# A change to a kernel

A Trainium2 kernel in raw Bass. Each change is traced through the code before it is run; then its result is given, and at the end why.

## The inputs

From the reference program:

~~~python
D_MODEL = 2048
BATCH = 1
SEQ = 256
DEPTH = 1
HEAD_DIM = 128
NSA_HEADS = 8
NSA_KV_HEADS = 2
CMP_LEN = 32
CMP_STRIDE = 16
CMP_HIDDEN = 2 * HEAD_DIM
SEL_BLOCK = 64
SEL_TOP_N = 16
NSA_WINDOW = 512
NSA_Q_CHUNK = 64
SWA_HEADS = 8
SWA_KV_HEADS = 2
SWA_WINDOW = 128
MOBA_HEADS = 8
MOBA_KV_HEADS = 2
MOBA_BLOCK = 256
MOBA_TOP_K = 3
MOBA_Q_CHUNK = 16
BAND_BLOCK = 128
N_BUCKETS = 32
BUCKET_MAX_DIST = 128
TOTAL_HEADS = NSA_HEADS + SWA_HEADS + MOBA_HEADS
N_BRANCHES = 3
MIX_WIDTH = NSA_HEADS * HEAD_DIM
D_FF = 4 * D_MODEL
RMS_EPS = 1e-6
NEG_INF = -1e30
FORCE_SCORE = 1e30
TINY = 1e-30
SPLIT_POINTS = tuple(int(v) for v in np.cumsum(SPLIT_SIZES)[:-1])
D_IN = sum(SPLIT_SIZES)
DEPTH_2 = 2
CHUNK = 64
Q_BLOCK = 128
NORM_EPS = 1e-6
A_HEADS = 8
A_HEAD_DIM = 128
IDX_HEADS = 16
IDX_DIM = 64
TOPK_MAX = 256
POOL_WINDOWS = (2, 4, 8, 16)
POOL_GROUP = 256
POOL_WIDTH = POOL_GROUP * len(POOL_WINDOWS)
C_HEADS = 8
Q_LORA = 512
KV_LORA = 256
QK_NOPE = 128
QK_ROPE = 64
def setup_inputs(seed=0):
    out = dict(first_inputs(seed))
    for name, value in second_inputs(seed + 1).items():
        if name != "x":
            out[name + "_2"] = value
    return out
def setup_inputs(seed=0):
    import zlib
    import numpy as np
    out = dict(_drawn_inputs(seed))
    spreads = {}
    factors = {'swa_sinks': 4.01,
     'norm_mix': 3.519,
     'q_norm_g_2': 8.0,
     'kv_norm_g_2': 4.335,
     'lru_ba_2': 200.0,
     'lru_bx_2': 153.408,
     'lru_conv_b_2': 64.0,
     'lru_wa_2': 35.768,
     'lru_lambda_2': 26.432,
     'lru_conv_w_2': 8.0,
     'lru_wx_2': 8.0}
    for name, (base, spread) in spreads.items():
        noise = np.random.default_rng([zlib.crc32(name.encode()), seed]).standard_normal(out[name].shape)
        drawn = base * np.exp(spread * noise) if base else spread * noise
        out[name] = jnp.asarray(drawn.astype(out[name].dtype))
    for name, factor in factors.items():
        out[name] = (out[name] * factor).astype(out[name].dtype)
    return out
~~~

## The kernel

This version passes the check below. Parts that the changes do not touch are left out, as marked.

~~~python
from contextlib import ExitStack
import numpy as np
import concourse.bass as bass
from concourse import mybir
F32 = mybir.dt.float32
F32R = mybir.dt.float32r
I32 = mybir.dt.int32
ALU = mybir.AluOpType
ACT = mybir.ActivationFunctionType
AX = mybir.AxisListType.X
P = 128
TOK = 256
D = 2048
# ... lines 14 to 19 left out
SPLIT = 4
# ... lines 21 to 23 left out
BW = 512
NCH = 8
BIAS_ROWS = 32
BIAS_IN = 16 * 2 * (P // BIAS_ROWS)
HEADS, KV = 8, 2
HD = 128
# ... lines 30 to 85 left out
def build_program(nc, d):
    with ExitStack() as ctx:
        def sb(name, shape, dt=F32):
            return ctx.enter_context(nc.sbuf_tensor(name, shape, dt))
        def sem(name):
            return ctx.enter_context(nc.semaphore(name))
        xres = sb("xres", [P, 2, D])
# ... lines 93 to 96 left out
        l_both = sb("l_both", [P, KT, 2 * TOK], F32R)
        lh = (l_both[:, :, 0:TOK], l_both[:, :, TOK:2 * TOK])
# ... lines 99 to 104 left out
        ident = sb("ident_sb", [P, P])
# ... lines 106 to 112 left out
        main = sb("main", [P, 11136])
        ps = ctx.enter_context(nc.psum_tensor("ps", [P, 8, 512], F32))
        scr = nc.dram_tensor("bias_rows", [24, BIAS_ROWS, 384], F32, kind="Internal").ap()
        def view(tensor, off, *dims):
            n = int(np.prod(dims))
            v = tensor[:, off:off + n]
            if len(dims) == 2:
                v = v.rearrange("p (a b) -> p a b", a=dims[0])
            if len(dims) == 3:
                v = v.rearrange("p (a b c) -> p a b c", a=dims[0], b=dims[1])
            return v
        raw_in = [sem(f"raw_in{i}") for i in range(RING)]
        hi_done, lo_done, chunk_used = sem("hi_done"), sem("lo_done"), sem("chunk_used")
        acc_free = sem("acc_free")
        rows_ready = sem("rows_ready")
        tp_done, thi_done, lhs_ready = sem("tp_done"), sem("thi_done"), sem("lhs_ready")
        cleared = sem("cleared")
        thi_half, lhs_half = sem("thi_half"), sem("lhs_half")
# ... lines 131 to 136 stand in the diff
        cmp_sum = sem("cmp_sum")
        merged = sem("merged")
        dve_seq, squares_done, pool_seq = sem("dve_seq"), sem("squares_done"), sem("pool_seq")
        stat_v, stat_a = sem("stat_v"), sem("stat_a")
        tt_done, half_out, x_rows, xt_pe, xt_hi, xt_lo, norm_v = [sem(n) for n in (
            "tt_done", "half_out", "x_rows", "xt_pe", "xt_hi", "xt_lo", "norm_v")]
        post_v, post_a, next_v, next_a = [sem(n) for n in ("post_v", "post_a", "next_v", "next_a")]
        at_t, at_qk, at_s, at_l, at_mx, at_e, at_r, at_p = [sem("at_" + n) for n in ("t", "qk", "s", "l", "mx", "e", "r", "p")]
        at_pt, at_ptc, at_pv, at_pvg, at_ohi, at_o = [sem("at_" + n) for n in ("pt", "ptc", "pv", "pvg", "ohi", "o")]
        out_st = sem("out_st")
        pool_pe, pool_dve, pool_act, lru_pe, conv_ready = [sem(n) for n in ("pool_pe", "pool_dve", "pool_act", "lru_pe", "conv_ready")]
        sp_v, sp_a = sem("sp_v"), sem("sp_a")
        ix_rows, ix_t, ix_q, ix_s, ix_r, ix_d = [sem("ix_" + n) for n in ("rows", "t", "q", "s", "r", "d")]
        conv_a, conv_m, hid_hi, hid_ready = [sem(n) for n in ("conv_a", "conv_m", "hid_hi", "hid_ready")]
        aux_in, lru_v, lru_a, rope_v, rope_a = [sem(n) for n in ("aux_in", "lru_v", "lru_a", "rope_v", "rope_a")]
        mlp_a, mlp_hi, mlp_lo = sem("mlp_a"), sem("mlp_hi"), sem("mlp_lo")
        rb_v, rb_pe, rb_a, z_a, z_v, conv_z, conv_d = [sem(n) for n in ("rb_v", "rb_pe", "rb_a", "z_a", "z_v", "conv_z", "conv_d")]
        row0_pe, row0_free = [sem(n) for n in ("row0_pe", "row0_free")]
# ... lines 155 to 166 left out
        tp4 = ps[:, 4:6, :].rearrange("p a (b c) -> p (a b) c", b=2)
# ... lines 168 to 195 left out
        gwide = late[:, 0:D]
# ... lines 197 to 217 left out
        def load_block(sp, q, w, row0, col, width=BW, nch=NCH, k0=0, kt=2):
            for c in range(nch):
                rows = w[row0 + P * kt * c:row0 + P * kt * (c + 1), :]
# ... lines 221 to 224 left out
        def split_hi(act, q, ks):
            for k in ks:
# ... lines 227 to 232 left out
                nc.scalar.activation(w_hi[:, k % RING, 0:n], raw[:, k % RING, 0:n], ACT.Copy).then_inc(hi_done, 1)
# ... lines 234 to 258 left out
        def mm_half(pe, q, k, lhs, kts, out, tt, first, last, w=BW):
# ... lines 260 to 331 left out
        def turn(pe, t, rows, ready, n=4, tp=None):
# ... lines 333 to 366 left out
        def gains(name, layer=0):
            a = PACK[name] + 16 * layer
            return pk[:, a:a + 16]
# ... lines 370 to 398 left out
        def bank(T, kind, n):
# ... lines 400 to 402 left out
        def pe_attend(pe, us, n0, e0, g0, T, between=None):
# ... lines 404 to 450 left out
        def act_attend(act, us, n0, e0, g0, T, between=None):
            ends = [j for j, u in enumerate(us) if u.last]
            for i in range(len(us) + out_lag(T)):
# ... lines 454 to 476 left out
                if 0 <= j < len(us) and us[j].last:
                    u, g = us[j], g0 + ends.index(j)
                    act.wait_ge(at_pv, n0 + j + 1)
                    nc.scalar.activation(u.out[0], ps[:, bank(T, "bo", g), 0:TOK], ACT.Copy).then_inc(at_ohi, 1)
        def dve_attend(dve, us, n0, g0, T, chain, between=None, ahead=None):
            ends = [j for j, u in enumerate(us) if u.last]
            for i in range(len(us) + out_lag(T)):
# ... lines 484 to 519 left out
                if 0 <= j < len(us):
# ... lines 521 to 525 left out
                    nc.vector.tensor_copy(T["pt"][n % 2][0:kk, 0:w], ps[0:kk, bank(T, "bp", n), 0:w]).then_inc(at_ptc, 1)
# ... lines 527 to 544 left out
        parts_d = [view(main, a, 2, BW) for a in (3072, 8272, 9296)]
        PAD = 16
        pu, pa, pb = [view(late, 1088 * j, 4, PAD + TOK) for j in range(3)]
        pu1, pb1 = [view(m_rows[:, j], 0, 4, PAD + TOK) for j in range(2)]
        pool_out = ps[:, 6:8, :].rearrange("p a (b c) -> p (a b) c", b=2)
        inv_head = view(late, 3264, 4, PAD)
        score = late[:, 2944:3328]
        relu_h = [late[:, 3328 + 384 * j:3712 + 384 * j] for j in range(2)]
        sel_mask, lim = main[:, 4176:4560], main[:, 4560:4944]
        ki2, kiT = view(main, 10400, 2, P), main[:, 10656:10912]
        wi_s, top1, top0 = main[:, 10912:10944], main[:, 10944:10952], main[:, 10952:10960]
        macc = view(main, 0, 2, D)
        hid2 = view(main, 4096, 2, BW)
        z4 = view(main, 4096, 4, TOK)
        tp_first = ps[:, 2:4, :].rearrange("p a (b c) -> p (a b) c", b=2)
# ... lines 560 to 565 stand in the diff
        junk = [late[:, 2944 + BW * j:2944 + BW * (j + 1)] for j in range(2)]
        zc = view(main, 0, 2, CD_X)
        zx, zy = view(main, 1664, 2, 1024), view(main, 0, 2, BW)
        rr, ii = view(main, 1664, 8, TOK), view(main, 3712, 8, TOK)
        xin, xc = view(main, 5760, 8, 3 + TOK), view(main, 7832, 8, TOK)
        mul = view(main, 5760, 8, TOK)
        decay_a, gy = view(late, 0, 8, TOK), (view(late, 2048, 4, TOK), view(main, 3712, 4, TOK))
        zq, zkv = m_rows[:, :, 0:1536], l_rows[:, :, 1536:3584]
        parts_m = [macc[:, :, BW * b:BW * (b + 1)] for b in (1, 2, 3)]
        qrow, kr2, krT = m_rows[:, :, 3584:4096].rearrange("p t (h c) -> p t h c", h=8), view(cst, 0, 2, P), main[:, 10112:10368]
        krT = (krT, cst[:, 2 * P:4 * P])
        qrT = view(late, 3072, 4, TOK)
# ... lines 578 to 593 left out
        O2, O4, O6 = 2, 4, 6
        Q_AB, Q_ABO, Q_F0, Q_CD, Q_CDO, Q_F1 = 68, 79, 83, 107, 114, 118
        U_AB, U_ABO, U_F0, U_CD, U_CDO, U_F1 = 72, 83, 90, 114, 127, 134
# ... lines 597 to 600 left out
        ud = [Unit([zab[:, tt, HD * h:HD * (h + 1)] for tt in range(2)], [zab[:, tt, 1024 + HD * h:1024 + HD * (h + 1)] for tt in range(2)],
# ... lines 602 to 604 left out
        um = [Unit([zq[:, tt, 192 * h:192 * h + HD] for tt in range(2)], [zkv[:, tt, 256 * h:256 * h + HD] for tt in range(2)],
                   [zkv[:, tt, 256 * h + HD:256 * h + 2 * HD] for tt in range(2)], cmask2, (mh[0][:, h, :], mh[1][:, h, :]),
                   TD["qk"][h % 2][:, 0:TOK], TD["qk"][h % 2][:, TOK:2 * TOK], scale=SM_MLA,
                   rope=(qrT[:, h // 2, :], krT[h % 2]))
              for h in range(HEADS)]
        HALVES = [t + b for t in (0, T_O, T_X1) for b in range(4)] + [T_CD]
# ... lines 611 to 616 stand in the diff
        AB_BLOCKS += [(BW * j, BW) for j in range(6)]
        AB_POOL = 5
        CD_BLOCKS = ((0, 512), (512, 320), (832, 512), (1344, 512), (1856, 512), (2368, 512))
        CD_W, CD_QU, CD_Y1, CD_KU, CD_END = [O2 + n for n in (40, 42, 48, 56, 60)]
# ... lines 621 to 624 left out
        for b, plan in ((2, BOTH), (3, BOTH), (4, LAST)):
            s0 = sum(n is None for n, _ in A_ORDER)
# ... lines 627 to 636 left out
        AMID_A, AMID_B, AMID_C = (4, 1, 32), (36, 1, 48), (4, 2, 28)
        OUT_ORDER = [(b, 1) for b in (1, 2, 3)] + [(0, 1), (0, 0)] + [(b, 0) for b in (1, 2, 3)]
        OUT_PARTS, OUT_ENDS = 12, (20, 24, 28, 32)
        AMID_OUT = (0, 1, OUT_PARTS)
        R_M, R_AB, R_CD = 6, 11, 14
# ... lines 642 to 647 left out
        def _(sp):
# ... lines 649 to 655 left out
            sp.dma_start(ident[:], d["ident"]).then_inc(ident_in, 16)
            sp.dma_start(xres[:, :, 0:2 * P], x_cols(0, 2 * P)).then_inc(x_half, 16)
            sp.dma_start(pk[:, a:n], d["pack"][:, a:n]).then_inc(head_in, 16)
            sp.dma_start(raw[:, 0, 0:w], wi[0:P, c:c + w]).then_inc(w_first, 16)
            sp.dma_start(raw[:, 0, w:2 * w], wi[P:2 * P, c:c + w]).then_inc(raw_in[0], 16)
            sp.dma_start(xres[:, :, 2 * P:BW], x_cols(2 * P, BW)).then_inc(x_in[0], 16)
            sp.dma_start(raw[:, 1, 0:w], wi[2 * P:3 * P, c:c + w]).then_inc(w_second, 16)
            sp.dma_start(raw[:, 1, w:2 * w], wi[3 * P:4 * P, c:c + w]).then_inc(raw_in[1], 16)
            sp.dma_start(xres[:, :, BW:BW + 2 * P], x_cols(BW, BW + 2 * P)).then_inc(x_third, 16)
            load_block(sp, 0, wi, 4 * P, c, width=w, nch=1, k0=2)
            sp.dma_start(xres[:, :, BW + 2 * P:2 * BW], x_cols(BW + 2 * P, 2 * BW)).then_inc(x_in[1], 16)
# ... lines 667 to 672 left out
            for k in range(NCH, len(A_ORDER)):
                b, c = A_ORDER[k]
                if b is None:
                    rows = d["cmp_w1"][c // NCH][4 * P * (c % NCH):4 * P * (c % NCH + 1), :]
# ... lines 677 to 736 left out
            for tt in range(2):
                for h in range(2):
                    sp.wait_ge(x_rows, 24 + 4 * tt + 2 * h + 2)
                    sp.dma_start(d["out"][P * tt:P * (tt + 1), 2 * BW * h:2 * BW * (h + 1)],
                                 xres[:, tt, 2 * BW * h:2 * BW * (h + 1)]).then_inc(out_st, 16)
            sp.wait_ge(out_st, 64)
        @block.gpsimd
        def _(pool):
# ... lines 745 to 754 left out
            pool.dma_start(sinkb, d["swa_sinks"].to_broadcast([P, HEADS])).then_inc(small_in, 16)
# ... lines 756 to 759 left out
            pool.dma_start(scr, r_rows.unsqueeze(1).to_broadcast([24, BIAS_ROWS, 384])).then_inc(scr_st, 16)
# ... lines 761 to 776 left out
            pool.sem_inc(merged, 1)
            with pool.Fori(0, 2) as i:
                for e in range(2):
                    pool.wait_ge(acc_free, U_M + 8 + 2 * e + 2 + 4 * i)
                    o = main[:, bass.ds(2 * BW * e + 4 * BW * i, 2 * BW)].rearrange("p (t c) -> p t c", t=2)
                    nc.gpsimd.tensor_tensor(o, o, ybuf, ALU.add).then_inc(merged, 1)
            for n in range(4):
                pool.wait_ge(acc_free, U_M + 16 + 2 * n + 2)
                o = mix[n]
                nc.gpsimd.tensor_tensor(o, o, ybuf, ALU.add).then_inc(merged, 1)
            pool.wait_ge(chunk_used, 8 * Q_O)
            pool.dma_start(gwide, d["norm_final"].to_broadcast([P, D])).then_inc(gain_in, 16)
            pool.wait_ge(gain_in, 16)
            for b in range(4):
                pool.wait_ge(squares_done, 16 + 4 * b + 2)
# ... lines 792 to 800 stand in the diff
                    nc.gpsimd.tensor_tensor(o, o, g, ALU.mult).then_inc(merged, 1)
            def load_mixer_end(layer):
                pool.wait_ge(at_o, G_L if layer == 0 else G_ALL)
                pool.wait_ge(at_pv, N_L if layer == 0 else N_ALL)
                pool.dma_start(gpost_mix, d["mix_post"][layer:layer + 1, :].to_broadcast([P, D])).then_inc(gain_in, 16)
                pool.dma_start(fcw.rearrange("p a b -> p (a b)"), d["ffn_conv_w"][layer]).then_inc(gain_in, 16)
                pool.dma_start(fcb, d["ffn_conv_b"][layer]).then_inc(gain_in, 16)
            def load_ffn_gains(layer):
                pool.wait_ge(acc_free, (U_F0, U_F1)[layer])
                pool.dma_start(gpost_ffn, d["ffn_post"][layer:layer + 1, :].to_broadcast([P, D])).then_inc(gain_in, 16)
            pool.wait_ge(merged, 13)
# ... lines 812 to 814 left out
            pool.dma_start(inv_head.rearrange("p a b -> p (a b)"), d["inv_head"].to_broadcast([P, 64])).then_inc(aux_in, 16)
            pool.wait_ge(pool_dve, 2)
# ... lines 817 to 856 stand in the diff
            first_products(0, (0,), lh[1], w_hi)
# ... lines 858 to 865 stand in the diff
            turn_part(4, (x_third, 16)).then_inc(tp_half, 1)
            pe.wait_ge(thi_done, 1)
            pe.wait_ge(hi_first, 2)
            first_products(1, (0,), lh[0], w_hi)
            pe.wait_ge(lhs_ready, 1)
# ... lines 871 to 873 left out
            turn_part(6, (x_in[1], 16)).then_inc(tp_done, 1)
# ... lines 875 to 877 left out
            pe.wait_ge(lo_done, 2)
            first_products(1, (1,), lh[0], w_lo).then_inc(chunk_used, 1)
# ... lines 880 to 886 stand in the diff
            for c in range(3, NCH):
                if c % 2 == 0:
                    pe.wait_ge(lhs_half, c // 2 + 1)
                else:
                    pe.wait_ge(lhs_ready, c // 2 + 1)
# ... lines 892 to 909 left out
            def cmp_chunk(n, k):
                s, c = n // NCH, n % NCH
                if n == 0:
                    pe.wait_ge(lhs_ready, T_CMP + 1)
# ... lines 914 to 965 left out
            def merge_chunks(c0, c1):
                for c in range(c0, c1):
                    n, k = c // 12, c % 12
                    j = k if k < 8 else k - 8
                    rows, kts = lh if k < 8 else mh, (2 * j, 2 * j + 1)
# ... lines 971 to 1008 left out
            def mlp_group(q, u, r, first=False, last=False):
                for b in range(4):
                    hook = None
                    if first and b == 0:
                        def hook(c):
                            if c == 1:
                                turn(pe, T_O + 3, xres[:, :, 3 * BW:4 * BW], (acc_free, U_O + 4))
                    turned_block(pe, q + b, u + b, range(4) if b % 2 == 0 else range(4, 8), hook=hook,
                                 need=(lhs_ready, T_O) if first and b == 0 else None)
                for b in range(4):
                    hook = None
                    if last and b > 0:
                        def hook(b=b):
                            turn(pe, T_X1 + b - 1, xres[:, :, BW * (b - 1):BW * b], (merged, 9 + b))
# ... lines 1023 to 1029 stand in the diff
                pe.wait_ge(pool_dve, 1 + b)
                pe.wait_ge(raw_in[b], 16 * (Q_AB + AB_POOL + 1))
                pw = raw[:, b, :].rearrange("p (k c) -> p k c", k=4)
                for j in range(4):
                    o = (pool_out, tp4)[b][:, j, :]
# ... lines 1035 to 1041 left out
            def index_step(p):
                if p == 0:
                    pe.wait_ge(ix_rows, 1)
                    pe.wait_ge(pool_dve, 6)
                    pe.wait_ge(lhs_ready, T_PU + 2)
# ... lines 1047 to 1098 left out
            def mixer_out(q, o, u, r, us, n, e, g):
                pe_attend(pe, us, n, e, g, TD, lambda i: out_chunks(q, o, u, r, amid(AMID_OUT, i - 1), amid(AMID_OUT, i)))
                pe.wait_ge(at_qk, e + HEADS)
                out_chunks(q, o, u, r, OUT_PARTS, OUT_ENDS[0] - 4)
                pe.wait_ge(at_l, n + HEADS)
                pe.wait_ge(at_ptc, n + HEADS)
                pe.wait_ge(at_o, g + HEADS)
                out_chunks(q, o, u, r, OUT_ENDS[0] - 4, OUT_ENDS[2])
                pe.wait_ge(acc_free, u + 5)
# ... lines 1108 to 1219 left out
            pe.wait_ge(lhs_ready, T_CD + 2)
# ... lines 1221 to 1235 left out
            pe.wait_ge(lhs_ready, T_CD + 7)
# ... lines 1237 to 1242 left out
        def _(act):
# ... lines 1244 to 1255 left out
            def squares_m(b):
                for tt in range(2):
                    square(macc[:, tt, BW * b:BW * (b + 1)], ssp[:, tt, b:b + 1])
# ... lines 1259 to 1261 left out
            def scaled(b, u, used, dst, scale, par, w=BW, func=ACT.Copy, row0=None):
                act.wait_ge(*((chunk_used, used) if row0 is None else (row0_pe, row0)))
                for tt in range(2):
                    if tt == 1 and row0 is not None:
                        act.wait_ge(chunk_used, used)
                    i = nc.scalar.activation(dst(tt), acc(par, w)[:, tt, :], func, scale=scale[:, tt:tt + 1])
                    if tt == 0 and row0 is not None:
                        i.then_inc(row0_free, 1)
# ... lines 1270 to 1299 stand in the diff
                split_hi(act, 0, range(2 * j + 2, min(8, 2 * j + 4)))
            act.wait_ge(pack_in, 16)
            for j in range(4):
                split_hi(act, 0, (8 + j,))
                squares(xres[:, :, BW * j:BW * (j + 1)], j, ssp)
# ... lines 1305 to 1315 left out
            i.then_inc(thi_done, 1)
# ... lines 1317 to 1328 left out
            nc.scalar.activation(hgr.rearrange("p (s h) -> p s h", s=2), ps[0:60, 4:6, 0:256], ACT.Copy).then_inc(cmp_gelu, 1)
# ... lines 1330 to 1340 left out
            def bc_amid(plan, i):
                done, before = amid(plan, i - 1), amid(plan, i - 2)
# ... lines 1343 to 1355 left out
            def merge_amid(i):
                done, before = amid(AMID_C, i - 1), amid(AMID_C, i - 2) if i > 0 else 0
# ... lines 1358 to 1387 left out
            def mlp_group(q, u, r, last=False):
                for b in range(4):
# ... lines 1390 to 1392 left out
                    nc.scalar.activation(hid, ps[:, 4 * (b % 2):4 * (b % 2) + 4, TOK:2 * TOK], ACT.Copy).then_inc(mlp_a, 1)
                    split_hi(act, q + b, (12, 13))
                    act.wait_ge(rows_ready, r + b + 1)
                    nc.scalar.activation(mh[0][:, 4 * b:4 * b + 4, :], hid, ACT.Copy).then_inc(mlp_hi, 1)
# ... lines 1397 to 1457 left out
            def mixer_out(q, o, u, us, n, e, g):
                act_attend(act, us, n, e, g, TD, lambda i: split_hi(
                    act, q, range(o + (SPLIT if i == 0 else split_to(AMID_OUT, i - 1)), o + split_to(AMID_OUT, i))))
                at = split_to(AMID_OUT, HEADS + 3)
                for b, end in enumerate(OUT_ENDS[:3]):
                    to = end + SPLIT + b // 2 * 2
                    split_hi(act, q, range(o + at, o + to))
                    at = to
                    if b == 2:
                        sqrt_table()
                    act.wait_ge(acc_free, u + 3 + b + 1)
                    squares_m(b)
# ... lines 1470 to 1482 left out
            def x_hi(s, i, gain):
                b, tt = X_TURNS[i]
                act.wait_ge(xt_pe, 8 * s + i + 1)
                for j in range(4):
                    k = 4 * b + j
                    m = nc.scalar.activation(lh[0][:, k, P * tt:P * (tt + 1)], x_bank(i, j), ACT.Copy,
                                             scale=gain[:, k:k + 1])
# ... lines 1490 to 1512 left out
            def ffn(s, q, o, u, t, c0, layer):
                act.wait_ge(gain_in, 16 * (4 + 4 * layer))
                for g in range(2):
                    for j in range(4):
                        for val in range(2):
# ... lines 1518 to 1523 left out
                            else:
                                act.wait_ge(chunk_used, 8 * (q + b) + o + 8)
                                act.wait_ge(conv_d, cn)
                                nc.scalar.activation(z4, ps[:, 4 * val:4 * val + 4, TOK:2 * TOK], ACT.Copy).then_inc(z_a, 1)
# ... lines 1528 to 1541 left out
                            i.then_inc(thi_done if b == 0 else conv_z, 1)
                            split_hi(act, q + b, (o + 14, o + 15))
                            if b == 0:
                                act.wait_ge(rb_pe, layer + 1)
                                nc.scalar.activation(rbc, ps[:, 0, 0:TOK], ACT.Copy).then_inc(rb_a, 1)
                            if val:
                                n = (cn + 1) // 2
                                act.wait_ge(conv_ready, n)
                                nc.scalar.activation(mh[0][:, 4 * j:4 * j + 4, :], cg, ACT.Copy).then_inc(hid_hi, 1)
# ... lines 1551 to 1580 left out
            def splits(k0, k1):
                split_hi(act, Q_CD, range(O2 + k0, O2 + k1))
            def evict(n, used, dst, scale="rstd", w=BW, row0=None):
                scaled(0, 0, 8 * Q_CD + O2 + used, dst, ST[scale], (U_CD + n) % 2, w=w, row0=row0)
            def turned(t, to, func=ACT.Copy):
                act.wait_ge(tp_done, t + 1)
                nc.scalar.activation(to, tp4, func).then_inc(thi_done, 1)
# ... lines 1588 to 1607 left out
            nc.scalar.activation(half, ang, ACT.Sin, scale=0.5).then_inc(rope_a, 1)
# ... lines 1609 to 1621 left out
            lru_gates(3)
            splits(45, 48)
            act.wait_ge(tp_done, T_CD + 5)
# ... lines 1625 to 1636 stand in the diff
            nc.scalar.activation(mul, mul, ACT.Sqrt, scale=-1.0).then_inc(lru_a, 1)
            splits(53, 57)
            turned(T_CD + 5, qrT)
            def evict_kv(n):
                evict(9 + n, 57 + n, lambda tt: zkv[:, tt, BW * n:BW * (n + 1)], "rkv", row0=R_CD if n == 3 else None)
# ... lines 1642 to 1646 left out
            nc.scalar.activation(mh[0][:, 8:12, :], xc[:, 0:4, :], ACT.Copy).then_inc(lru_a, 1)
# ... lines 1648 to 1655 left out
            nc.scalar.activation(mh[0][:, 12:16, :], xc[:, 4:8, :], ACT.Copy).then_inc(lru_a, 1)
# ... lines 1657 to 1663 left out
        def _(dve):
            seq = [0]
            def chain(i):
                seq[0] += 1
                i.then_inc(dve_seq, 1)
                dve.wait_ge(dve_seq, seq[0])
# ... lines 1670 to 1676 left out
            def bias_rows():
# ... lines 1678 to 1680 left out
                nc.vector.tensor_tensor(tbc.rearrange("p h (s c) -> p h s c", s=2),
                                        ps[:, 7, 0:256].rearrange("p (s c h) -> p h s c", s=2, h=HEADS)[:, :, :, 0:N_CMP],
                                        ccon[:, 0:30].rearrange("p (s c) -> p s c", s=2).unsqueeze(1).to_broadcast([P, HEADS, 2, N_CMP]), ALU.add)
# ... lines 1684 to 1688 left out
            def windows():
                dve.wait_ge(tp_done, T_CMP + 1)
                for x in range(4):
                    a = tp4[:, x, 0:1]
                    win = bass.AP(a.tensor, a.offset, [a.ap[0], [1, CMP_LEN], [CMP_STRIDE, N_CMP]])
# ... lines 1694 to 1699 stand in the diff
                    s = slice(N_CMP * (x % 2), N_CMP * (x % 2 + 1))
# ... lines 1701 to 1732 stand in the diff
                split_lo(dve, 0, range(2 * j + 2, min(8, 2 * j + 4)))
            dve.wait_ge(pack_in, 16)
# ... lines 1735 to 1788 left out
            def merge_ended(i):
                done, before = amid(AMID_C, i - 1), amid(AMID_C, i - 2) if i > 0 else 0
# ... lines 1791 to 1801 left out
            def branch_unit(q, e, u, dst, merges=None):
# ... lines 1803 to 1805 left out
                if merges is not None:
                    wait(dve, merged, merges)
# ... lines 1808 to 1890 left out
            def pool_sums(b):
                dve.wait_ge(aux_in, 16)
                dve.wait_ge(thi_done, T_PU + b + 1)
                dve.sem_inc(lhs_ready, 1)
# ... lines 1895 to 1978 left out
            def last_half(s, u, par, tt, old, gpost):
                if tt == 0:
                    dve.wait_ge(tt_done, s + 1)
                    dve.wait_ge(acc_free, u)
                    dve.wait_ge(gain_in, 16 * GAINS_IN[s])
                o = macc[:, tt, 3 * BW:4 * BW]
# ... lines 1985 to 1987 left out
                i = nc.vector.tensor_tensor(hid2[:, tt, :], o, gpost[:, 3 * BW:4 * BW], ALU.mult)
# ... lines 1989 to 1991 left out
                    chain(i)
            def post_rstd(s, tt):
# ... lines 1994 to 2003 stand in the diff
                for j in range(4):
                    k = 4 * b + j
# ... lines 2006 to 2012 left out
            def seam(s, q, o, k0, u, par, old, gpost, gain):
# ... lines 2014 to 2041 left out
                dve.wait_ge(squares_done, SQ_POST[s] + 16)
                chain(nc.vector.tensor_reduce(ST["tmp2"], ssp2, AX, ALU.add))
# ... lines 2044 to 2050 stand in the diff
                        n, to = done // 4 - 1, parts[done // 4 - 1]
                        if n < 2:
                            dve.wait_ge(row0_pe, r + n + 1)
                            nc.vector.tensor_copy(to[:, 0, :], acc(0)[:, 0, :]).then_inc(row0_free, 1)
                            dve.wait_ge(chunk_used, 8 * q + o + done)
                            nc.vector.tensor_copy(to[:, 1, :], acc(0)[:, 1, :]).then_inc(acc_free, 1)
                        else:
                            dve.wait_ge(chunk_used, 8 * q + o + done)
                            nc.vector.tensor_copy(to, acc(0)).then_inc(acc_free, 1)
                def out_amid(i):
                    split_lo(dve, q, range(o + (SPLIT if i == 0 else split_to(AMID_OUT, i - 1)), o + split_to(AMID_OUT, i)))
                dve_attend(dve, us, n, g, TD, chain, out_amid, out_ended)
                out_ended(HEADS + 4)
                out_amid(HEADS + 4)
                at = split_to(AMID_OUT, HEADS + 4)
                for b, end in enumerate(OUT_ENDS[:3]):
                    to = end + SPLIT + b // 2 * 2
                    split_lo(dve, q, range(o + at, o + to))
                    at = to
                    dve.wait_ge(chunk_used, 8 * q + o + end)
                    dve.wait_ge(acc_free, u + 3 + b)
                    to, a = macc[:, :, BW * b:BW * (b + 1)], acc((3 + b) % 2)
                    if b == 0:
# ... lines 2074 to 2079 stand in the diff
                for tt in range(2):
                    i = nc.vector.tensor_copy(rb[:, tt, :], ST["rstd"][:, tt:tt + 1].to_broadcast([P, P]))
                i.then_inc(rb_v, 1)
                for g in range(2):
                    for j in range(4):
                        for val in range(2):
# ... lines 2086 to 2088 left out
                            if b > 0:
# ... lines 2090 to 2094 left out
                                nc.vector.tensor_tensor(z4, z4, rbc.unsqueeze(1).to_broadcast([P, 4, TOK]), ALU.mult).then_inc(z_v, 1)
                            split_lo(dve, q + b, (o + 12, o + 13))
                            dst, z = cv if val else cg, tp_first if b == 0 else z4
                            dve.wait_ge(*((thi_done, t + 1) if b == 0 else (conv_z, cn - layer)))
# ... lines 2099 to 2107 left out
                            if b == 0:
                                dve.wait_ge(conv_d, cn + 1)
                                dve.sem_inc(lhs_ready, 1)
# ... lines 2111 to 2120 left out
                    for b in range(4):
                        x = q + 12 * g + 8 + b
                        if g == 1 and b == 3:
                            continue
                        split_lo(dve, x, range(o + 8, o + 12))
# ... lines 2126 to 2132 stand in the diff
            def tap(c, n):
                a = PACK["lru_w"] + 8 * c + n
                return pk[:, a:a + 1]
# ... lines 2136 to 2157 left out
            def splits(k0, k1):
                split_lo(dve, Q_CD, range(O2 + k0, O2 + k1))
            def taken(t):
                dve.wait_ge(thi_done, t + 1)
                dve.sem_inc(lhs_ready, 1)
# ... lines 2163 to 2177 left out
            def rotate(x1, x2, c, s, t1, t2, y1, y2, done):
# ... lines 2179 to 2183 left out
                y2(t1, t2, ALU.add).then_inc(done, 1)
# ... lines 2185 to 2242 left out
            dve.wait_ge(thi_done, T_CD + 8)
            dve.sem_inc(lhs_ready, 1)
            nc.vector.tensor_tensor(xc[:, 4:8, :], xc[:, 4:8, :], gy[1], ALU.mult).then_inc(lru_v, 1)
# ... lines 2246 to 2252 stand in the diff
            for tt in range(2):
                if tt == 1:
                    dve.wait_ge(chunk_used, 8 * (Q_F1 + 23) + O6 + 8)
                last_half(3, U_F1 + 23, (U_F1 + 3) % 2, tt, macc3, gpost_ffn)
# ... lines 2257 to 2301 left out
~~~

## The check

Each version is built for the chip and then run in the instruction-level simulator with its race detector on. The run must end, and the outputs must be finite and agree with the reference within bounds. A version can fail by a data race, a semaphore race, a deadlock, NaN or inf, wrong values, a read of memory that it has not written, or a refusal by the build. The simulator fills memory that was never written with NaN and refuses most reads of bytes that still belong to an earlier tile.

## Change 1, to the kernel above

~~~diff
--- before.py
+++ after.py
@@ -131,6 +131,9 @@
         x_in = [sem(f"x_in{i}") for i in range(4)]
         x_half, x_third, tp_half, w_first, w_second, hi_first, lo_first, pack_in = [
             sem(n) for n in ("x_half", "x_third", "tp_half", "w_first", "w_second", "hi_first", "lo_first", "pack_in")]
+        zeros_in, tp_tile, first_row = sem("zeros_in"), sem("tp_tile"), sem("first_row")
+        zeros = main[:, 0:P]
+        tp_start = [ps[:, bank, at:at + TOK] for bank, at in ((4, 0), (5, 0), (6, 0), (6, TOK), (4, 0), (4, TOK), (5, 0), (5, TOK))]
         head_in, ident_in, small_in, tb_in, scr_st, gain_in = sem("head_in"), sem("ident_in"), sem("small_in"), sem("tb_in"), sem("scr_st"), sem("gain_in")
         setup_pe, setup_dve = sem("setup_pe"), sem("setup_dve")
         cw_ready, cmp_gelu, cmp_pe, cmp_done = sem("cw_ready"), sem("cmp_gelu"), sem("cmp_pe"), sem("cmp_done")
@@ -560,6 +563,7 @@
         rb, rbc = view(main, 9472, 2, P), main[:, 9728:9984]
         FFN_ACC = ((0, 1, 2, 3), (0, 2, 3, 1))
         cg, cv = view(main, 5120, 4, TOK), view(main, 6144, 4, TOK)
+        scaled2 = view(main, 5120, 2, BW)
         fcw, fcb = view(main, 7168, 3, 64), main[:, 7360:7424]
         gpost_ffn = main[:, 7424:7424 + D]
         gpost_mix = late[:, 0:D]
@@ -611,6 +615,7 @@
         X_TURNS = [(0, 0), (1, 0), (0, 1), (1, 1), (2, 0), (2, 1), (3, 0), (3, 1)]
         SQ_POST, SQ_NEXT = (32, 48, 68, 84), (40, 56, 76)
         GAINS_IN = (4, 5, 8, 9)
+        SCALED = (2, 3, 2, 3)
         N_D, N_L, N_ALL = N_END, N_END + 8, N_END + 16
         G_D, G_L, G_ALL = G_END, G_END + 8, G_END + 16
         AB_BLOCKS = [(AB_KI + AB_TAIL * j, AB_TAIL) for j in range(3)] + [(AB_QI + BW * j, BW) for j in range(2)]
@@ -792,9 +797,9 @@
                 o = xres[:, :, BW * b:BW * (b + 1)]
                 g = gwide[:, BW * b:BW * (b + 1)].unsqueeze(1).to_broadcast([P, 2, BW])
                 nc.gpsimd.tensor_tensor(o, o, g, ALU.mult).then_inc(merged, 1)
-            def scaled_out(squares0, gwide, gains_in):
+            def scaled_out(squares0, gwide, gains_in, blocks):
                 pool.wait_ge(*gains_in)
-                for b in range(3):
+                for b in range(blocks):
                     pool.wait_ge(squares_done, squares0 + 2 * b + 2)
                     o = macc[:, :, BW * b:BW * (b + 1)]
                     g = gwide[:, BW * b:BW * (b + 1)].unsqueeze(1).to_broadcast([P, 2, BW])
@@ -817,40 +822,46 @@
             pool.dma_start(lim, d["chunk_lim"]).then_inc(aux_in, 16)
             pool_attend(pool, ud, N_D, TD)
             load_mixer_end(0)
-            scaled_out(32, gpost_mix, (gain_in, 16 * 4))
+            scaled_out(32, gpost_mix, (gain_in, 16 * 4), SCALED[0])
             load_ffn_gains(0)
-            scaled_out(48, gpost_ffn, (gain_in, 16 * 5))
+            scaled_out(48, gpost_ffn, (gain_in, 16 * 5), SCALED[1])
             pool.dma_start(cmask2, d["chunk_mask"]).then_inc(aux_in, 16)
             pool.dma_start(pos_i[:], d["positions"]).then_inc(aux_in, 16)
             pool.dma_start(freq_sb, d["freq"].to_broadcast([P, 32])).then_inc(aux_in, 16)
             pool_attend(pool, um, N_L, TD)
             load_mixer_end(1)
-            scaled_out(68, gpost_mix, (gain_in, 16 * 8))
+            scaled_out(68, gpost_mix, (gain_in, 16 * 8), SCALED[2])
             load_ffn_gains(1)
-            scaled_out(84, gpost_ffn, (gain_in, 16 * 9))
+            scaled_out(84, gpost_ffn, (gain_in, 16 * 9), SCALED[3])
         @block.tensor
         def _(pe):
-            pe.wait_ge(ident_in, 16)
-            def warm(n):
+            def warm(n, rows):
                 for j in range(n):
-                    nc.tensor.transpose(ps[:, 7, P * (j % 4):P * (j % 4 + 1)], ident[:], ident[:])
+                    nc.tensor.matmul(ps[:, 7, P * (j % 4):P * (j % 4 + 1)], rows, rows, start=True, stop=True)
             def turn_x(j):
                 turn(pe, j, xres[:, :, BW * j:BW * (j + 1)], (x_in[j], 16))
+            def turn_tile(j):
+                for tt in range(2):
+                    m = nc.tensor.transpose(tp_start[j][:, tt * P:(tt + 1) * P], xres[:, tt, j * P:(j + 1) * P], ident[:])
+                return m
             def turn_part(j0, in_):
                 pe.wait_ge(*in_)
-                for j in (j0, j0 + 1):
-                    for tt in range(2):
-                        m = nc.tensor.transpose(tp4[:, j % 4, tt * P:(tt + 1) * P], xres[:, tt, j * P:(j + 1) * P], ident[:])
-                return m
+                turn_tile(j0)
+                return turn_tile(j0 + 1)
             def first_products(k, js, xs, w, first=False):
                 for j in js:
                     for tt in range(2):
                         m = nc.tensor.matmul(acc(0)[:, tt, :], xs[:, 2 * k + j, tt * P:(tt + 1) * P], w[:, k, BW * j:BW * (j + 1)],
                                              start=first, stop=False)
                 return m
-            warm(10)
-            turn_part(0, (x_half, 16)).then_inc(tp_half, 1)
-            pe.wait_ge(thi_half, 1)
+            pe.wait_ge(zeros_in, 1)
+            warm(15, zeros)
+            pe.wait_ge(ident_in, 16)
+            pe.wait_ge(x_half, 16)
+            turn_tile(0).then_inc(tp_tile, 1)
+            turn_tile(1).then_inc(tp_half, 1)
+            warm(6, ident[:])
+            pe.wait_ge(first_row, 1)
             pe.wait_ge(hi_first, 1)
             first_products(0, (0,), lh[0], w_hi, first=True)
             pe.wait_ge(lhs_half, 1)
@@ -858,8 +869,10 @@
             pe.wait_ge(lo_first, 1)
             first_products(0, (0,), lh[0], w_lo)
             turn_part(2, (x_in[0], 16)).then_inc(tp_done, 1)
+            pe.wait_ge(thi_half, 1)
             pe.wait_ge(hi_done, 1)
             first_products(0, (1,), lh[0], w_hi)
+            pe.wait_ge(lhs_half, 2)
             first_products(0, (1,), lh[1], w_hi)
             pe.wait_ge(lo_done, 1)
             first_products(0, (1,), lh[0], w_lo).then_inc(chunk_used, 1)
@@ -880,7 +893,7 @@
             pe.wait_ge(thi_half, 2)
             pe.wait_ge(hi_done, 3)
             first_products(2, (0, 1), lh[0], w_hi)
-            pe.wait_ge(lhs_half, 2)
+            pe.wait_ge(lhs_half, 3)
             first_products(2, (0, 1), lh[1], w_hi)
             pe.wait_ge(lo_done, 3)
             first_products(2, (0, 1), lh[0], w_lo).then_inc(chunk_used, 1)
@@ -1023,7 +1036,7 @@
                     mm_block(pe, q + 4 + b, u + 4 + b, O_ACC[b] if last else b, mh, need=(mlp_lo, r + 1) if b == 0 else None,
                              hook=hook, hook_at=3)
             mlp_group(Q_MLP, U_MLP, 0, first=True)
-            with pe.Fori(1, 3) as g:
+            for g in (1, 2):
                 mlp_group(Q_MLP + 8 * g, U_MLP + 8 * g, 4 * g)
             mlp_group(Q_MLP + 24, U_MLP + 24, 12, last=True)
             def pool_product(b):
@@ -1270,30 +1283,30 @@
                 i.then_inc(acc_free, 1)
             act.wait_ge(ident_in, 16)
             nc.scalar.activation(st[:, 82:83], ident[:, 0:1], ACT.Copy)
-            def first_hi(j, done):
-                for k in (j, j + 1):
-                    i = nc.scalar.activation(lh[0][:, k, :], tp4[:, k % 4, :], ACT.Copy, scale=gains("norm_mix")[:, k:k + 1])
+            def first_hi(js, done):
+                for k in js:
+                    i = nc.scalar.activation(lh[0][:, k, :], tp_start[k], ACT.Copy, scale=gains("norm_mix")[:, k:k + 1])
                 i.then_inc(done, 1)
             def first_w_hi(k, j, done):
                 nc.scalar.activation(w_hi[:, k, BW * j:BW * (j + 1)], raw[:, k, BW * j:BW * (j + 1)], ACT.Copy).then_inc(done, 1)
+            act.wait_ge(w_first, 16)
+            first_w_hi(0, 0, hi_first)
             act.wait_ge(head_in, 16)
             act.wait_ge(tp_half, 1)
-            first_hi(0, thi_half)
-            act.wait_ge(w_first, 16)
-            first_w_hi(0, 0, hi_first)
+            first_hi((1,), thi_half)
             act.wait_ge(raw_in[0], 16)
             first_w_hi(0, 1, hi_done)
             act.wait_ge(w_second, 16)
             first_w_hi(1, 0, hi_first)
             act.wait_ge(tp_done, 1)
-            first_hi(2, thi_done)
+            first_hi((2, 3), thi_done)
             act.wait_ge(raw_in[1], 16)
             first_w_hi(1, 1, hi_done)
             act.wait_ge(tp_half, 2)
-            first_hi(4, thi_half)
+            first_hi((4, 5), thi_half)
             split_hi(act, 0, (2,))
             act.wait_ge(tp_done, 2)
-            first_hi(6, thi_done)
+            first_hi((6, 7), thi_done)
             split_hi(act, 0, range(3, 6))
             for j in range(2, 4):
                 turn_hi(act, j, tiles(lh, 4 * j), gains("norm_mix")[:, 4 * j:4 * j + 4])
@@ -1625,12 +1638,13 @@
             nc.scalar.activation(krT[0][0:ROPE, :], tp4[0:ROPE, 0, :], ACT.Copy)
             nc.scalar.activation(krT[1][ROPE:P, :], tp4[ROPE:P, 0, :], ACT.Copy).then_inc(thi_done, 1)
             evict(5, 44, lambda tt: zq[:, tt, 0:BW], "rq")
+            splits(48, 49)
             lru_exp()
-            splits(48, 49)
+            splits(49, 50)
             evict(6, 46, lambda tt: zq[:, tt, BW:2 * BW], "rq")
-            splits(49, 50)
+            splits(50, 51)
             lru_tanh()
-            splits(50, 52)
+            splits(51, 52)
             evict(7, 48, lambda tt: zq[:, tt, 2 * BW:3 * BW], "rq")
             splits(52, 53)
             act.wait_ge(lru_v, 3)
@@ -1694,6 +1708,7 @@
                     i = nc.vector.tensor_tensor(cwin[x].rearrange("p (l c) -> p l c", l=CMP_LEN), win,
                                                 post[:, x // 2, :].unsqueeze(2).to_broadcast([P, CMP_LEN, N_CMP]), ALU.add)
                 i.then_inc(cw_ready, 1)
+            nc.vector.memset(zeros, 0.0).then_inc(zeros_in, 1)
             def windows_lo():
                 dve.wait_ge(thi_done, T_CMP + 1)
                 for x in range(4):
@@ -1701,32 +1716,36 @@
                     i = nc.vector.tensor_tensor(ch[1][:, x // 2, :, s], cwin[x].rearrange("p (l c) -> p l c", l=CMP_LEN),
                                                 ch[0][:, x // 2, :, s].bitcast(F32), ALU.subtract)
                 i.then_inc(lhs_ready, 1)
-            def first_lo(j, done):
-                for k in (j, j + 1):
-                    i = nc.vector.scalar_tensor_tensor(lh[1][:, k, :], tp4[:, k % 4, :], gains("norm_mix")[:, k:k + 1],
+            def first_lo(js, done):
+                for k in js:
+                    i = nc.vector.scalar_tensor_tensor(lh[1][:, k, :], tp_start[k], gains("norm_mix")[:, k:k + 1],
                                                        lh[0][:, k, :].bitcast(F32), ALU.mult, ALU.subtract)
                 i.then_inc(done, 1)
             def first_w_lo(k, j, done):
                 nc.vector.tensor_tensor(w_lo[:, k, BW * j:BW * (j + 1)], raw[:, k, BW * j:BW * (j + 1)],
                                         w_hi[:, k, BW * j:BW * (j + 1)].bitcast(F32), ALU.subtract).then_inc(done, 1)
             dve.wait_ge(head_in, 16)
-            dve.wait_ge(thi_half, 1)
-            first_lo(0, lhs_half)
+            dve.wait_ge(tp_tile, 1)
+            nc.vector.tensor_scalar(lh[0][:, 0, :], tp_start[0], gains("norm_mix")[:, 0:1], None, ALU.mult).then_inc(first_row, 1)
+            dve.wait_ge(first_row, 1)
+            first_lo((0,), lhs_half)
             dve.wait_ge(hi_first, 1)
             first_w_lo(0, 0, lo_first)
+            dve.wait_ge(thi_half, 1)
+            first_lo((1,), lhs_half)
             dve.wait_ge(hi_done, 1)
             first_w_lo(0, 1, lo_done)
             dve.wait_ge(hi_first, 2)
             first_w_lo(1, 0, lo_first)
             dve.wait_ge(thi_done, 1)
-            first_lo(2, lhs_ready)
+            first_lo((2, 3), lhs_ready)
             dve.wait_ge(hi_done, 2)
             first_w_lo(1, 1, lo_done)
             dve.wait_ge(thi_half, 2)
-            first_lo(4, lhs_half)
+            first_lo((4, 5), lhs_half)
             split_lo(dve, 0, (2,))
             dve.wait_ge(thi_done, 2)
-            first_lo(6, lhs_ready)
+            first_lo((6, 7), lhs_ready)
             split_lo(dve, 0, range(3, 6))
             for j in range(2, 4):
                 turn_lo(dve, j, tiles(lh, 4 * j), gains("norm_mix")[:, 4 * j:4 * j + 4])
@@ -1994,10 +2013,15 @@
                 dve.wait_ge(post_a, 2 * s + tt + 1)
                 chain(nc.vector.reciprocal(ST["tmp1"][:, tt:tt + 1], ST["root2"][:, tt:tt + 1]))
             def normed(s, b, tt):
-                if b < 3:
-                    dve.wait_ge(merged, 13 + 3 * s + b + 1)
+                if b < SCALED[s]:
+                    dve.wait_ge(merged, 13 + sum(SCALED[:s]) + b + 1)
                 o = xres[:, tt, BW * b:BW * (b + 1)]
-                m = macc[:, tt, BW * b:BW * (b + 1)] if b < 3 else hid2[:, tt, :]
+                if b == 3:
+                    m = hid2[:, tt, :]
+                elif b < SCALED[s]:
+                    m = macc[:, tt, BW * b:BW * (b + 1)]
+                else:
+                    m = scaled2[:, tt, :]
                 nc.vector.scalar_tensor_tensor(o, m, ST["tmp1"][:, tt:tt + 1], o, ALU.mult, ALU.add).then_inc(x_rows, 1)
             def x_lo(s, i, gain):
                 b, tt = X_TURNS[i]
@@ -2044,7 +2068,7 @@
                 nc.vector.tensor_scalar(ST["tmp2"], ST["tmp2"], EPS, None, ALU.add).then_inc(next_v, 1)
                 dve.wait_ge(next_a, s + 1)
                 nc.vector.reciprocal(ST["rstd"], ST["root"]).then_inc(norm_v, 1)
-            def mixer_out(q, o, u, r, us, n, g, parts):
+            def mixer_out(q, o, u, r, us, n, g, parts, gains_in):
                 def out_ended(i):
                     done = amid(AMID_OUT, i - 1)
                     if i > 0 and done % 4 == 0 and done > amid(AMID_OUT, i - 2):
@@ -2074,6 +2098,10 @@
                         nc.vector.tensor_copy(to, a).then_inc(acc_free, 1)
                     else:
                         nc.vector.tensor_tensor(to, a, parts[b - 1], ALU.add).then_inc(acc_free, 1)
+                    if b == 2:
+                        dve.wait_ge(gain_in, 16 * gains_in)
+                        dve.wait_ge(acc_free, u + 4 + b)
+                        chain(nc.vector.tensor_tensor(scaled2, to, gpost_mix[:, BW * b:BW * (b + 1)].unsqueeze(1).to_broadcast([P, 2, BW]), ALU.mult))
             def ffn(q, o, u, t, c0, layer):
                 dve.wait_ge(gain_in, 16 * (4 + 4 * layer))
                 dve.wait_ge(norm_v, 2 * layer + 1)
@@ -2126,7 +2154,7 @@
                         store_m(8 * x + o + 8, u + 12 * g + 8 + b, FFN_ACC[g][b], b, g == 1)
                         split_lo(dve, x, range(o + 12, o + 16))
             macc3 = macc[:, :, 3 * BW:4 * BW]
-            mixer_out(Q_ABO, O2, U_ABO, R_AB, ud, N_D, G_D, parts_d)
+            mixer_out(Q_ABO, O2, U_ABO, R_AB, ud, N_D, G_D, parts_d, GAINS_IN[0])
             seam(0, Q_F0, O2, 2, U_ABO + 6, 0, parts_d[2], gpost_mix, gains("ffn_pre"))
             ffn(Q_F0, O2, U_F0, T_F0, 0, 0)
             seam(1, Q_CD, O2, 0, U_F0 + 23, (U_F0 + 3) % 2, macc3, gpost_ffn, gains("mix_pre", 1))
@@ -2246,7 +2274,7 @@
             splits(62, 64)
             dve.wait_ge(lru_a, 9)
             nc.vector.tensor_tensor(mh[1][:, 12:16, :], xc[:, 4:8, :], mh[0][:, 12:16, :].bitcast(F32), ALU.subtract).then_inc(lru_v, 1)
-            mixer_out(Q_CDO, O6, U_CDO, R_CD, um, N_L, G_L, parts_m)
+            mixer_out(Q_CDO, O6, U_CDO, R_CD, um, N_L, G_L, parts_m, GAINS_IN[2])
             seam(2, Q_F1, O6, 2, U_CDO + 6, 0, parts_m[2], gpost_mix, gains("ffn_pre", 1))
             ffn(Q_F1, O6, U_F1, T_F1, 16, 1)
             post_sums(3)
~~~

### Trace

1. Hunks in order.
 - @131: semaphores zeros_in, tp_tile, first_row; `zeros = main[:, 0:P]`; `tp_start`, eight transpose slots in PSUM banks 4, 5, 6.
 - @560, @611: `scaled2` = main 5120..6143; `SCALED = (2, 3, 2, 3)`.
 - @792, @817: Pool `scaled_out` loops over `blocks`.
 - @817, @858, @880: the PE warms up on zeros, turns tiles 0 and 1 one by one, adds `lhs_half` waits for 2, and changes one from 2 to 3.
 - @1023: a PE Fori becomes a Python loop.
 - @1270: ACT takes tile 1 only, then pairs.
 - @1625: split order on ACT shifts by one.
 - @1694, @1701: DVE memset of zeros; DVE makes tile 0 hi and lo, then tile 1 lo, then pairs.
 - @1994, @2044, @2074, @2126, @2246: `normed` thresholds and source, `scaled2` written in `mixer_out`, new argument.

2. Zeros. `nc.vector.memset(zeros, 0.0).then_inc(zeros_in, 1)` sits between helper definitions, so it is traced before `dve.wait_ge(head_in, 16)`. The PE waits for zeros_in 1 before `warm(15, zeros)`, so the bytes are written first. The fp32 matmul into bank 7 with SBUF operands is legal. Who next writes main 0..127 lies in lines left out; that point stays unproved.

3. PSUM slots. Tile 0 is bank 4, tile 1 is bank 5, tiles 2 and 3 are bank 6, tiles 4 and 5 bank 4, tiles 6 and 7 bank 5. Can the PE write a bank that is being read? DVE reads bank 4 for tile 0 until its lo, which gives lhs_half 1; the PE waits for that before tiles 4 and 5. Tile 1 is read in bank 5 by ACT (thi_half 1), then by DVE (lhs_half 2), and the PE waits for 2 before tiles 6 and 7. While DVE reads bank 4, the PE writes bank 5. The Trainium skill's PSUM page makes a collision a matter of bank and quadrant, and these differ. ACT and DVE take bank 6 in turn through thi_done. These slots close.

4. Tile 0 hi. DVE writes `lh[0][:, 0, :]`, increments first_row, waits for first_row 1, then reads it in `first_lo((0,))`. The PE waits for first_row 1 and hi_first 1 before the first product. The same-engine read-after-write is covered by a wait. Closed.

5. Count lhs_half before the change. `first_lo(0, lhs_half)` gives 1 and `first_lo(4, lhs_half)` gives 2. The PE asks for 1, then 2 for chunk 2. The later loop reads:
 `for c in range(3, NCH): if c % 2 == 0: pe.wait_ge(lhs_half, c // 2 + 1)`.
 So c = 4 asks for 3 and c = 6 asks for 4. Chunk 4 uses tiles 8 and 9, the first half of `turn_lo(dve, 2, ...)`; chunk 6 uses tiles 12 and 13, the first half of `turn_lo(dve, 3, ...)`. The body of turn_lo is left out, but the passing program needs counts 3 and 4, and the two turns are what produces those tiles. The odd chunks agree: lhs_ready is 1 and 2 from `first_lo(2)` and `first_lo(6)`, and c = 3, 5, 7 ask for 2, 3, 4.

6. Count lhs_half after it. `first_lo((0,))` gives 1, `first_lo((1,))` gives 2, `first_lo((4, 5))` gives 3. The turns for j = 2 and j = 3 then give 4 and 5. The diff raises chunk 2's wait from 2 to 3, but no hunk contains the loop over c. So c = 4 still asks for 3, which tiles 4 and 5 already satisfy, and c = 6 asks for 4, which tiles 8 and 9 satisfy.

7. Does some other wait cover chunk 4? DVE's order is `first_lo((6, 7), lhs_ready)`, `split_lo(dve, 0, range(3, 6))`, then `turn_lo` for j = 2. A wait on lo_done 5 for chunk 4's weights is met by that split, before the turn's lo rows exist. lhs_ready 2, asked at c = 3, is also met before it. hi_done 5 comes from ACT and says nothing about DVE. For chunk 6, lo_done 7 comes from `range(2 * j + 2, ...)` at j = 2, again before turn_lo for j = 3. Lines 892 to 909 are left out, but turning block 3 through tp4 needs lhs_ready 3, and making that precede chunk 4 would have made the old wait on lhs_half 3 needless. On the printed lines nothing orders the PE's read of `lh[1]` tiles 8 and 9 after DVE's write. The same holds at tiles 12 and 13.

8. Fori to a Python loop: groups 1 and 2 get q = Q_MLP + 8g, u = U_MLP + 8g and r = 4g, the same values. Closed.

9. ACT splits: 48, then 49, 50, 51, 52 cover the same set 48..52 in ascending order. An earlier 48 still precedes its later uses; no index is doubled or dropped.

10. `merged` totals. Before, the base for seam s was 13 + 3s. Now 13 + sum(SCALED[:s]) gives 13, 15, 18, 20, and Pool produces 2, 3, 2, 3. For s = 1, b = 2 the wait is 18, exactly reached. For s = 0, b = 2, m is `scaled2`, written by DVE under `chain`, so it is complete before normed.

11. `scaled2` at 5120..6143 is disjoint from macc (0..4095) and hid2 (4096..5119). It shares bytes with cg, first written in ffn after the seam. The new `dve.wait_ge(acc_free, u + 4 + b)` is u + 6, which DVE's own third `acc_free` increment gives. gain_in 64 and 128 come from load_mixer_end, which waits only on attention ends. No cycle appears.

12. Weighing. The extra lhs_half increment leaves the waits at c = 4 and c = 6 one short. The missing ordering holds on every schedule, whatever the timing. Reading unwritten rows of l_both as NaN is a possible companion if the PE really runs ahead, but the race detector should object to the unordered write and read first. The forecast is a data race on the lo rows of tiles 8 and 9, between DVE's turn_lo and the PE's chunk 4 product.

Verdict before the run: it fails with a data race (chance of passing: 7 in 100).

### Result

The version failed with a data race.

~~~text
RaceCondition: Single-core race (core 0)
WRITE(l_both) without proper synchronization with prior op READ(l_both) which is PE instruction #95, but this WRITE is only synchronized with PE instructions through #81.
Prior Instruction I-3201 :  PE Matmult out=[dt.float32@ps_set:[[4096, 128], [1, 512]]] in=[dt.float32r@w_lo_set+4096:[[8192, 128], [1, 512]], dt.float32r@l_both_set+4096:[[8192, 128], [1, 128]]] start_tensor_calc=False stop_tensor_calc=False tile_size=(128, 128) tile_position=(0, 0) 
Current Instruction I-18995 : ACT Activation wait:S[tp_done]>=3 out=[dt.float32r@l_both_set+4096:[[8192, 128], [1, 256]]] in=[dt.float32@ps_set+2048:[[4096, 128], [1, 256]], 0, dt.float32@pk_sb_set+8:[[182, 128], [1, 1]], 0] func=ActivationFunctionType.Copy 
~~~

## Trying a fix

Step 6 found it: the loop's `lhs_half` threshold stayed one short. I-3201, PE #95, reads `lh[0]` tile 8 (4096 / 512) in chunk 4's `w_lo` product; ACT's I-18995 writes that tile, ordered only after PE #81. The loop must count the extra increment.

~~~diff
--- before.py
+++ after.py
@@ -900,5 +900,5 @@
             for c in range(3, NCH):
                 if c % 2 == 0:
-                    pe.wait_ge(lhs_half, c // 2 + 1)
+                    pe.wait_ge(lhs_half, c // 2 + 2)
                 else:
                     pe.wait_ge(lhs_ready, c // 2 + 1)
~~~

Chunks 4 and 6 now ask for 4 and 5, the counts that the first halves of the turns for j = 2 and j = 3 should give after tiles 0, 1 and 4 to 5. The same turns were awaited before the change, so no new cycle is expected. The risks are a left-out wait on `lhs_half` with an absolute count, and a second fault around `zeros` or `scaled2` that this early race hid. Chance of passing: 87 in 100.

The patched version passed the check.

The run confirms that raising the loop's `lhs_half` threshold by one suffices for the check; the patched version was not run on a chip. The patch cures the fault and gives up no part of the change: chunks 4 and 6 wait for the same turns as in the original kernel. It mends both chunks in one line, so chunk 6 is not proven alone. The forecast's counts 4 and 5 rest on the left-out `turn_lo`.

## Why change 1 failed

A wait by absolute count guards a tile only while its threshold is at least the number of increments up to and including that tile's own. Before the change, `c // 2 + 1` counted one increment for each even chunk up to and including `c`, and that wait kept chunks 4 and 6 behind the first halves of the turns of blocks 2 and 3. The Trainium skill's overview says engines run in parallel and meet only through semaphores, so a chip could multiply stale rows too.

The trace in hindsight. The forecast of a data race was right, and steps 5 to 7 decided it. Step 12 forecast a pair that the run did not report: "a data race on the lo rows of tiles 8 and 9, between DVE's turn_lo and the PE's chunk 4 product". The message names the high half of tile 8, written by ACT and read in a product with `w_lo`. Step 7 looked at `lh[1]` alone, though the same late wait was likely the guard for the high rows too, since turn_lo would have to follow turn_hi. Steps 5 and 7 rested on left-out bodies for turn_lo and for the loop after its wait. The failing run settles that those left-out lines do not order chunk 4; for chunk 6 it settles nothing.

To carry over. When a change adds or removes an increment of a semaphore that is waited on by absolute count, recount every later wait on it, including computed waits in loops that the diff leaves alone, and check every buffer half which that wait guards.
